# A change to a kernel

A Trainium2 kernel in raw Bass. Each change is traced through the code before it is run; then its result is given, and at the end why.

## The inputs

From the reference program:

~~~python
D_MODEL = 1024
BATCH = 1
SEQ = 256
DEPTH = 2
N_MIXERS = 2
N_META = 16
RWKV_HEAD = 64
RWKV_HEADS = D_MODEL // RWKV_HEAD
DECAY_LORA = max(32, int(round(1.8 * D_MODEL ** 0.5 / 32)) * 32)
AAA_LORA = max(32, int(round(1.8 * D_MODEL ** 0.5 / 32)) * 32)
GATE_LORA = max(32, int(round(0.6 * D_MODEL ** 0.8 / 32)) * 32)
GN_EPS = 64e-5
ATT_HEADS = 16
ATT_KV_HEADS = 4
ATT_HEAD_DIM = D_MODEL // ATT_HEADS
ATT_GROUP = ATT_HEADS // ATT_KV_HEADS
WINDOW = 128
ATT_BLOCK = 128
QKV_WIDTH = (ATT_HEADS + 2 * ATT_KV_HEADS) * ATT_HEAD_DIM
N_BUCKETS = 32
MAX_DISTANCE = 128
N_EXPERTS = 64
TOP_K = 8
N_GROUPS = 8
TOPK_GROUPS = 4
EXPERT_FF = 256
SHARED_FF = 256
ROUTED_SCALE = 2.5
MOE_BLOCK = 256
DEEPNORM_ALPHA = (2 * DEPTH) ** 0.25
DEEPNORM_BETA = (8 * DEPTH) ** -0.25
LN_EPS = 1e-5
N_RWKV_LAYERS = (DEPTH + 1) // 2
N_ATT_LAYERS = DEPTH // 2
kernel_name = 'hybrid_rwkv7_swa_sink_moe_deepnorm'
F32 = jnp.float32
~~~

The reference program's inputs, by name, type and shape:

~~~text
x: float32 [1, 256, 1024]
meta: float32 [16, 1024]
rel_bias: float32 [32, 16]
rwkv_mu: float32 [1, 6, 1024]
rwkv_w0: float32 [1, 1024]
rwkv_w1: float32 [1, 1024, 64]
rwkv_w2: float32 [1, 64, 1024]
rwkv_a0: float32 [1, 1024]
rwkv_a1: float32 [1, 1024, 64]
rwkv_a2: float32 [1, 64, 1024]
rwkv_g1: float32 [1, 1024, 160]
rwkv_g2: float32 [1, 160, 1024]
rwkv_k_k: float32 [1, 1024]
rwkv_k_a: float32 [1, 1024]
rwkv_r_k: float32 [1, 16, 64]
rwkv_w_r: float32 [1, 1024, 1024]
rwkv_w_k: float32 [1, 1024, 1024]
rwkv_w_v: float32 [1, 1024, 1024]
rwkv_w_o: float32 [1, 1024, 1024]
rwkv_lnx_g: float32 [1, 1024]
rwkv_lnx_b: float32 [1, 1024]
attn_w_qkv: float32 [1, 1024, 1536]
attn_b_qkv: float32 [1, 1536]
attn_sinks: float32 [1, 16]
attn_w_o: float32 [1, 1024, 1024]
attn_b_o: float32 [1, 1024]
ln_mix_g: float32 [2, 1024]
ln_mix_b: float32 [2, 1024]
ln_ffn_g: float32 [2, 1024]
ln_ffn_b: float32 [2, 1024]
moe_router: float32 [2, 1024, 64]
moe_bias: float32 [2, 64]
moe_w_gate: float32 [2, 64, 1024, 256]
moe_w_up: float32 [2, 64, 1024, 256]
moe_w_down: float32 [2, 64, 256, 1024]
shared_w_gate: float32 [2, 1024, 256]
shared_w_up: float32 [2, 1024, 256]
shared_w_down: float32 [2, 256, 1024]
~~~

## The kernel

This version passes the check below. Parts that the changes do not touch are left out, as marked.

~~~python
from contextlib import ExitStack
import numpy as np
import concourse.bass as bass
from concourse import mybir
ALU = mybir.AluOpType
ACT = mybir.ActivationFunctionType
AX = mybir.AxisListType
F32 = mybir.dt.float32
I32 = mybir.dt.int32
D = 1024
SEQ = 256
META = 16
T = SEQ + META
P = 128
KC = D // P
TILES = [(0, 128), (128, 128), (256, 16)]
NT = len(TILES)
HEADS = 16
HD = 64
PAIRS = HEADS // 2
CHUNK = 32
BLOCK = 64
QUARTER = T // 4
HALF = 16
NCH = -(-T // CHUNK)
LORA = 64
GLORA = 160
GN_EPS = 64e-5
LN_EPS = 1e-5
EXP_HALF = float(np.exp(-0.5))
ALPHA = float((2 * 2) ** 0.25)
KV = 4
GROUP = HEADS // KV
WINDOW = 128
BUCKETS = 32
QKV = (HEADS + 2 * KV) * HD
E = 64
TOPK = 8
GROUPS = 8
GE = E // GROUPS
TOP_GROUPS = 4
FF = 256
# ... lines 43 to 49 stand in the diff
RING = 6
SLOT = 2048
OUT_OF_RANGE = 65536.0
HIDDEN = -1.0e30
BIASLEN = 2 * T
class Steps:
    def __init__(self, sem, order):
        self.sem, self.first, self.units, n = sem, {}, dict(order), 0
        for name, units in order:
            self.first[name] = n
            n += units
        self.total, self.done = n, 0
    def index(self, name, u=0):
        assert 0 <= u < self.units[name], (name, u)
        return self.first[name] + u
    def at(self, name, u=None):
        return self.sem, self.index(name, self.units[name] - 1 if u is None else u) + 1
    def step(self, name, u=0):
        assert self.index(name, u) == self.done, (name, u, self.index(name, u), self.done)
        self.done += 1
        return self.sem, 1
    def end(self):
        return self.sem, self.total
def t5_one_hot():
    exact = BUCKETS // 2
    d = np.arange(BIASLEN) - (T - 1)
    near = np.maximum(d, 1).astype(np.float32)
    ratio = np.log(near / np.float32(exact)) / np.float32(np.log(128 / exact))
    large = np.minimum(exact + (ratio * (BUCKETS - exact)).astype(np.int32), BUCKETS - 1)
    bucket = np.where(d < exact, np.maximum(d, 0), large)
    out = np.zeros((BUCKETS + 1, 2, BIASLEN), np.float32)
    for plane, hidden in enumerate(((d < 0) | (d >= WINDOW), d < 0)):
        out[np.where(hidden, BUCKETS, bucket), plane, np.arange(BIASLEN)] = 1.0
    return out
def hybrid_trunk(nc, I, out):
    with ExitStack() as ctx:
        def sb(name, shape, dt=F32):
            return ctx.enter_context(nc.sbuf_tensor(name, shape, dt))
        def sem(name):
            return ctx.enter_context(nc.semaphore(name))
        ps = ctx.enter_context(nc.psum_tensor("ps", [P, 8, 512], F32))
        ring = sb("ring", [P, RING, SLOT])
        h = sb("h", [P, NT, D])
        lnrow = sb("lnrow", [P, 2, D])
# ... lines 94 to 100 left out
        headrow = sb("headrow", [P, D])
# ... lines 102 to 106 left out
        before = sb("before", [P, P])
# ... lines 108 to 111 left out
        arena = sb("arena", [P, ARENA])
# ... lines 113 to 123 left out
        routed = [nc.dram_tensor(f"routed{l}", (T * TOPK, D), F32, kind="Internal").ap() for l in range(2)]
        hrows_d = [nc.dram_tensor(f"hrows{l}", (2 * T, D // 2), F32, kind="Internal").ap() for l in range(2)]
# ... lines 126 to 137 left out
        rows_stored = sem("rows_stored")
# ... lines 139 to 167 left out
        def states(t, who, *cs):
            return [s for c in cs if t == 1 for s in state_order(c, who)]
# ... lines 170 to 217 left out
        H_ORDER = [(0, 2, 1), (1, 2, 0)]
        ROW_ORDER = [(0, 0, 1, 2, 1), (1, 1, 0, 2, 0)]
        moe_pe = [Steps(sem(f"route_pe{l}"), [(f"hT{t}", 1 if t == 2 else 2) for t in H_ORDER[l]]
                        + [("lg", 1), ("sT", 1), ("sg0", 1), ("su0", 1), ("pos", 1), ("sg1", 1), ("su1", 1), ("sd", 6)])
                  for l in range(2)]
        moe_act = [Steps(sem(f"route_act{l}"), [(f"hT{t}", 1) for t in H_ORDER[l]] + [("sig", 1), ("sc", 1), ("sg0", 1), ("sg1", 1)]) for l in range(2)]
        moe_dve = [Steps(sem(f"route_dve{l}"),
                         [(f"{n}{t}", 1) for n, t in zip(("hT", "row", "hT", "row", "row"), ROW_ORDER[l])]
                         + [("choice", 1), ("top2", 24), ("gs", 1), ("rank", 5), ("hide", 1), ("mask", 1),
                            ("top8", 3), ("taken", 3), ("sel", 1), ("g0", 1), ("gsum", 1), ("g1", 1), ("g2", 1),
                            ("kr", 1), ("dest", 3), ("posm", 1), ("max", 1), ("maxi", 1), ("sm0", 1), ("sm1", 1),
                            ("sd", 6)]) for l in range(2)]
# ... lines 230 to 316 left out
        shared_loaded = [sem(f"shared_loaded{j}") for j in range(3)]
# ... lines 318 to 382 left out
        S = [view(UX + 9 * 512 + 256 + 512 * i, PAIRS, HD) for i in range(2)]
# ... lines 384 to 387 left out
        x0 = view(UX + 256, NT, D)
        facc = view(2 * 2176, NT, D)
# ... lines 390 to 398 left out
        few_o = [view(UX, D, rows=META), view(25440, D, rows=META)]
# ... lines 400 to 404 left out
        mv = small[:, 220:226].rearrange("p (t s) -> p t s", t=NT)
        std = small[:, 226:229]
        rstd = small[:, 229:232]
        (PW0, PA0, PKK, PKA, PRK, PLG, PLB) = range(7)
        relt_hidden = relt[BUCKETS:BUCKETS + 1, :]
        MIXBUF = {1: 0, 2: 1, 4: 2, 0: 0, 3: 1, 5: 0}
        def tmpN(c):
            return vT[:, c, :]
        def tpos(row, cols):
            return (row, cols.start)
        def param(i, c):
            return par[:, 8 * i + c:8 * i + c + 1]
        block = ctx.enter_context(nc.Block())
        def psum_of(steps, name, u=0):
            return ps[:, steps.index(name, u) % 8, :]
        def bank_free(eng, steps, evac, name, u=0):
            i = steps.index(name, u) - 8
            if i < 0:
                return
            for nm, first in steps.first.items():
                if first <= i < first + steps.units[nm]:
                    eng.wait_ge(*evac(nm, i - first))
        def r_evac(nm, u):
            base = nm.split("_")[0]
            if base == "ba" and int(nm[-1]) != FEW:
                return rv.at(nm.replace("ba", "off"), u)
            if nm in rv.first and (nm not in ra.first):
                return rv.at(nm, u)
            if nm in ("xT", "r", "k", "v", "wh", "w", "ah", "a", "gh", "g", "n2s") or nm.startswith("tr"):
                return ra.at(nm, u)
            if nm == "bon":
                return rv.at("bonus", u)
            if nm == "mean":
                return rv.at("ym", u)
            if nm == "vars":
                return ra.at("std")
            if nm == "var":
                return rv.at(f"yn{u | 3}")
            if nm == "n2":
                return rv.at("kk", u | 3)
            if nm == "fw":
                return ra.at("fw")
            if nm == "o0":
                return rv.at(f"res{u}_0")
# ... lines 449 to 455 stand in the diff
        def a_evac(nm, u):
            if nm in ("qa", "qb", "kf", "fw") or nm.startswith("oT"):
                return aa.at(nm, None if nm == "fw" else u)
            if nm.startswith("sc"):
                return av.at("add" + nm[2:], u)
            if nm.startswith("pt"):
                return aa.at(nm) if u == key_banks(int(nm[2:])) - 1 else av.at(nm)
            if nm.startswith("pv"):
                return av.at("nm" + nm[2:])
            if nm[0] == "o":
                return av.at(f"res{nm[3]}_{nm[1]}")
            return av.at(nm, u)
        def phase_start(eng, *ends):
            for e in ends:
                eng.wait_ge(*e)
        def heads_of(g):
            return [4 * g + i for i in range(4)]
        def block_rows(r):
            return slice(BLOCK * r, BLOCK * r + BLOCK)
        def chunk_rows(j):
            return slice(CHUNK * j, CHUNK * j + CHUNK)
        def hrows(head):
            return slice(HD * (head % 2), HD * (head % 2) + HD)
        scaled_count = nc.gpsimd.alloc_register("scaled_count")
        copied_count, hidden_count = (nc.tensor.alloc_register(n) for n in ("copied_count", "hidden_count"))
        gathered_count = nc.tensor.alloc_register("gathered_count")
        index_count, turned_count = (nc.gpsimd.alloc_register(n) for n in ("index_count", "turned_count"))
        scattered_count = nc.sync.alloc_register("scattered_count")
        mhT = view(0, KC, T)
        macc = view(2176, NT, D)
        stage = view(2176, NT, D)
        xs = [view(at, 4 * P) for at in (5248, 7712, 8224, 29288)]
        xgT = view(5760, KC, SLOTS)
        guc = view(6272, 2 * P)
        silu = view(6528, 2, SLOTS)
        hidT = [view(6656 + 128 * b, 2, SLOTS) for b in range(2)]
        hot = [view(6912 + 384 * b, NT, 2 * SLOTS) for b in range(2)]
        sidx = [view(7680 + b, 1, rows=SLOTS, dt=I32) for b in range(8)]
        gate_s = [view(7688 + b, 1) for b in range(8)]
        gidx = [view(7696 + b, 1, dt=I32) for b in range(8)]
        row_at = view(7704, 1)
        ysc = [view(8736 + 1024 * b, D, rows=SLOTS) for b in range(4)]
        shared_w = [view(8736, SLOT), view(8736 + SLOT, SLOT), view(0, SLOT)]
        iota_s = view(30440, 2, 2 * SLOTS)
# ... lines 500 to 524 left out
        shm = view(16068, 2, T)
        rt = [view(17000, TOPK, D), view(5248, TOPK, D)]
        few = view(25192, D)
# ... lines 528 to 541 left out
        otok = view(18574, 2, D)
        otok_few = view(20622, 2, HD)
        aacc = view(20750, NT, D)
        borow = view(26464, D)
# ... lines 546 to 550 left out
        def rows_of(k):
            return P if BATCHES[k][0] == 2 else TILES[BATCHES[k][0]][1]
# ... lines 553 to 562 left out
        bL, bT_, bS, bC = 5, 6, (7, 1), 5
        def num(e, times=1, add=0, per=1):
            i, k = e
            v = times * (k // per) + add
            return v if isinstance(i, int) else i * (UNROLL * times // per) + v
        def wait(eng, s, value):
            if not isinstance(value, int) or value > 0:
                eng.wait_ge(s, value)
        def early(e, k):
            return isinstance(e[0], int) and e[1] == k
        def plus(e, k):
            return (e[0], e[1] + k)
        def column(array, e, width=1):
            at = num(e, width)
            return array[:, :, at:at + width] if isinstance(at, int) else array[:, :, bass.ds(at, width)]
# ... lines 578 to 582 left out
        def expert_weights(l, at):
            def one(w):
                return w[l][at:at + 1, :, :] if isinstance(at, int) else w[l][bass.ds(at, 1), :, :]
# ... lines 586 to 590 left out
        def mm_pick(dst, hot, vals):
            for t, (_, n) in enumerate(TILES):
# ... lines 593 to 614 left out
        def mm_down(dst, s, hid):
            for j in range(2):
                for half in range(2):
                    mm = nc.tensor.matmul(dst[SLOTS * half:SLOTS * half + SLOTS, :], hid[:, j, :],
                                          slot_of(s)[:, D * j + 512 * half:D * j + 512 * half + 512],
# ... lines 620 to 637 left out
        def sp_expert(sp, L, l, e):
            slots = e_slots(e)
            first = isinstance(e[0], int) and e[1] < SETS
# ... lines 641 to 657 left out
        def pe_expert(pe, L, l, e, this=True):
# ... lines 659 to 670 left out
            if this:
                copied, hidden = num(e, 1, L.base + 1), num(e, 1, L.base)
                if not isinstance(copied, int):
# ... lines 674 to 676 left out
                pe.wait_ge(*moe_dve[l].at("choice"))
# ... lines 678 to 680 left out
            if prev:
# ... lines 682 to 684 left out
                if early(q, 0):
                    pe.wait_ge(*moe_dve[l].at("maxi"))
# ... lines 687 to 690 left out
        def act_expert(act, L, e, this=True):
# ... lines 692 to 719 left out
        def dve_expert(dve, L, e, this=True):
# ... lines 721 to 737 left out
                                        gate_s[q[1] % 8][0:SLOTS], None, ALU.mult).then_inc(L.y_v, 1)
        def pool_gather(pool, L, l, e):
            picked, turned = num(e, 1, L.base + 1), num(plus(e, -4), 1, L.base + 1)
            if not isinstance(picked, int):
                pool.reg_add(index_count, index_count, 1)
                pool.reg_add(turned_count, turned_count, 1)
                picked, turned = index_count, turned_count
            pool.wait_ge(*moe_dve[l].at("choice"))
            if e[1] >= 4:
                pool.wait_ge(L.xt, turned)
            pool.wait_ge(L.index, picked)
            gather(l, xs[e[1] % 4], gidx[e[1] % 8]).then_inc(L.gathered[e[1] % 4], 16)
        def pool_scatter(pool, L, l, e):
            scaled = num(e, 1, L.base + 1)
            if not isinstance(scaled, int):
                pool.reg_add(scaled_count, scaled_count, 1)
                scaled = scaled_count
            pool.wait_ge(*moe_dve[l].at("choice"))
            pool.wait_ge(L.y_a, scaled)
            pool.wait_ge(L.y_v, scaled)
            scatter(l, ysc[e[1] % 4], sidx[e[1] % 8]).then_inc(L.scattered[e[1] % 4], 16)
        def over_experts(eng, body):
            for k in range(HEAD):
                body((0, k))
            with eng.Fori(0, (E - HEAD - TAIL) // UNROLL) as i:
                for j in range(UNROLL):
                    body((i, HEAD + j))
            for k in range(E - TAIL, E):
                body((0, k))
        def ahead(e, k):
            return not isinstance(e[0], int) or e[1] + k < E
        def e_before(e):
            return not isinstance(e[0], int) or e[1] >= 1
        def sp_experts(sp, L, l):
            over_experts(sp, lambda e: sp_expert(sp, L, l, e))
        SPARE_BANK = (7, 2)
        def keep_busy(bank, n):
            for _ in range(n):
                nc.tensor.matmul(ps[:, bank, :], ident[:, :], headrow[:, 0:512], start=True, stop=True)
        def mm_shared(pe, l, name, ks):
            which, half = name[1], int(name[2])
            j = "gu".index(which)
            for k in ks:
                w = shared_w[j][:, FF * k:FF * k + FF].rearrange("p (m j) -> p j m", j=2)
# ... lines 782 to 787 stand in the diff
            keep_busy(SPARE_BANK[1], 1)
            pe_pick(pe, L, (0, 0))
            pe_pick(pe, L, (0, 1))
            pe_pick(pe, L, (0, 2))
            keep_busy(SPARE_BANK[1], 4)
            pe_turn_x(pe, L, l, (0, 0))
            def body(e):
# ... lines 795 to 804 stand in the diff
            act.wait_ge(*moe_pe[l].at(f"sg{half}"))
            nc.scalar.activation(shid[:, half, :], ps[:, bS[0], 0:T], ACT.Silu).then_inc(*moe_act[l].step(f"sg{half}"))
# ... lines 807 to 815 stand in the diff
            over_experts(act, body)
            act_expert(act, L, (0, E), this=False)
        def dve_shared(dve, l, half):
            dve.wait_ge(*moe_act[l].at(f"sg{half}"))
            dve.wait_ge(*moe_pe[l].at(f"su{half}"))
            nc.vector.tensor_tensor(shm[:, half, :], shid[:, half, :], ps[:, bS[1], 0:T], ALU.mult)\
                .then_inc(*moe_dve[l].step(f"sm{half}"))
        def dve_experts(dve, L, l):
            dve_mark(dve, L, (0, 0))
            dve_mark(dve, L, (0, 1))
            dve_index(dve, L, (0, 0))
            dve_mark(dve, L, (0, 2))
            dve_index(dve, L, (0, 1))
            dve_index(dve, L, (0, 2))
            nc.vector.tensor_reduce(most, ps[:, bC, NT * E:NT * E + E], AX.X, ALU.max).then_inc(*moe_dve[l].step("max"))
            dve.wait_ge(*moe_dve[l].at("max"))
# ... lines 832 to 841 stand in the diff
            pool.reg_mov(scaled_count, num((0, HEAD - 2), 1, L.base + 1))
            pool.reg_mov(index_count, num((0, HEAD + 2), 1, L.base + 1))
            pool.reg_mov(turned_count, num((0, HEAD - 2), 1, L.base + 1))
            pool.wait_ge(rows_stored, 16 * 3 * (l + 1))
            pool.wait_ge(cleared, 4 * (l + 1))
            for k in range(3):
                pool_gather(pool, L, l, (0, k))
            def turn(e):
                if ahead(e, 3):
                    pool_gather(pool, L, l, plus(e, 3))
                if e_before(e):
                    pool_scatter(pool, L, l, plus(e, -1))
            over_experts(pool, turn)
            pool_scatter(pool, L, l, (0, E - 1))
        def all_scattered(eng, l):
            for s in main.scattered:
                eng.wait_ge(s, 4 * E * (l + 1))
        SPILLS = range(SLOTS, T, SLOTS)
        def run_spill(eng, l, body, counted=None):
            X = spill[l]
            eng.wait_ge(*moe_dve[l].at("maxi"))
            count = eng.value_load(mosti_of[l][0:1, 0:1], min_val=0, max_val=T)
            for p, first_slot in enumerate(SPILLS):
                with eng.If(count > first_slot):
                    with eng.Fori(0, E) as e:
                        n = e + p * E
                        body(X, e, n, first_slot)
                        if counted is not None:
                            eng.reg_add(counted, counted, 16)
                            eng.wait_ge(*moe_dve[l].at("choice"))
                        eng.wait_ge(X.scattered, n * 16 + 16 if counted is None else counted)
        def sp_spill(sp, l):
            sp.wait_ge(main.down, E * (l + 1))
            def body(X, e, n, first_slot):
                for s, src in zip(range(3), expert_weights(l, e)):
                    sp.dma_start(slot_view(s), src).then_inc(X.weights[s], 16)
            sp.reg_mov(scattered_count, 0)
            run_spill(sp, l, body, scattered_count)
        def pe_spill(pe, l):
            def body(X, e, n, first_slot):
                pe.wait_ge(X.onehot, n + 1)
                mm_pick(ps[:, bV, :], hot[0], values[:, :, bass.ds(e * 3, 3)]).then_inc(X.values, 1)
                pe.reg_add(copied_count, copied_count, 1)
                pe.reg_add(gathered_count, gathered_count, 16)
                pe.wait_ge(*moe_dve[l].at("choice"))
# ... lines 887 to 892 left out
                pe.wait_ge(*moe_dve[l].at("choice"))
# ... lines 894 to 927 left out
        def pool_spill(pool, l):
            def body(X, e, n, first_slot):
                pool.reg_add(scaled_count, scaled_count, 1)
                pool.wait_ge(*moe_dve[l].at("choice"))
                pool.wait_ge(X.index, scaled_count)
                gather(l, xs[0], gidx[0]).then_inc(X.gathered, 16)
                pool.wait_ge(*moe_dve[l].at("choice"))
# ... lines 935 to 945 left out
        def _(sp):
# ... lines 947 to 957 left out
            for l in range(2):
                sp.wait_ge(*(rp.at(f"y_{NCH - 1}") if l == 0 else av.at(f"neg{LAST}")))
                for j, w in enumerate((I["shared_w_gate"], I["shared_w_up"])):
                    sp.dma_start(shared_w[j], w[l].rearrange("(p k) n -> p (k n)", k=KC)).then_inc(shared_loaded[j], 16)
# ... lines 962 to 982 left out
        def _(pool):
# ... lines 984 to 1023 left out
            for j in range(4):
                rows = headrow[32 * j:32 * j + 32, :]
                select(rows, None, ALU.is_ge, 0, -HD, [[1, D]])
                select(rows, None, ALU.is_ge, HD - 1, HD, [[-1, D]])
# ... lines 1028 to 1060 left out
            for l in range(2):
# ... lines 1062 to 1102 left out
                if l == 0:
# ... lines 1104 to 1112 left out
                    for t, (r0, n) in enumerate(TILES):
                        nc.gpsimd.tensor_scalar(aacc[0:n, t, :], h[0:n, t, :], ALPHA, None, ALU.mult)\
# ... lines 1115 to 1120 left out
        def _(pe):
# ... lines 1122 to 1133 left out
            for k in range(KC):
                b = R("xT", k)
                for t, (r0, n) in enumerate(TILES):
                    xv = x0[0:n, t, :].rearrange("p (m k) -> p k m", k=KC)
                    m = nc.tensor.transpose(b[:, r0:r0 + n], xv[:, k, :], ident[0:n, 0:n])
# ... lines 1139 to 1217 left out
            for c in range(C8):
                b = R("g", c)
                mm_(b[:, 0:T], ring[:, s, P * c:P * c + P], ghid[:, 0, :], start=True, stop=False)
                mm_(b[:, 0:T], ring[0:GLORA - P, s, D + P * c:D + P * c + P], ghid[0:GLORA - P, 1, :],
# ... lines 1222 to 1244 left out
            def cross(t, name, lhs, rhs):
                banks = [R(f"{name}_{t}", side) for side in range(2)]
                for pr in range(PAIRS):
                    for r in range(2):
                        cols = slice(P * t + BLOCK * r, P * t + BLOCK * r + BLOCK)
# ... lines 1250 to 1277 left out
            def turn_tokens(t):
                cols = slice(P * t, P * t + P)
# ... lines 1280 to 1450 left out
            for c in range(C8):
                for q in range(4):
                    m = mm_(b[32 * q:32 * q + META, 0:256], yT[:, c, TILES[-1][0]:T],
                            slot3(landed[f"o{q}"][2])[:, c, :], start=(c == 0), stop=(c == C8 - 1))
            m.then_inc(*rp.step("fw"))
            for half in range(2):
                b, w = R(f"o1_{half}"), out_weights(half)
                for c in range(C8):
                    m = mm_(b, yT[:, c, P:2 * P], w[:, :, 256 * c:256 * c + 256], start=(c == 0), stop=(c == C8 - 1))
                m.then_inc(*rp.step(f"o1_{half}"))
            def moe(l, prev_dve):
                st = moe_pe[l]
                for t in H_ORDER[l]:
                    r0, n = TILES[t]
                    if t == H_ORDER[l][-1]:
                        keep_busy(SPARE_BANK[0], 2)
                    pe.wait_ge(*h_ready(l, t))
                    hv = h[0:n, t, :].rearrange("p (m k) -> p k m", k=KC)
                    per = KC if t == 2 else 4
                    for half in range(KC // per):
                        for i in range(per):
                            m = nc.tensor.transpose(ps[:, HT_BANKS[l][t][half], n * i:n * i + n], hv[:, per * half + i, :],
                                                    ident[0:n, 0:n])
                        m.then_inc(*st.step(f"hT{t}", half))
                keep_busy(SPARE_BANK[0], 3)
                pe.wait_ge(*moe_act[l].at(f"hT{H_ORDER[l][-1]}"))
                pe.wait_ge(*moe_dve[l].at(f"hT{[t for t in H_ORDER[l] if t < 2][-1]}"))
                for k in range(KC):
                    for half in range(2):
                        m = mm_(ps[E * half:E * half + E, bL, 0:P + META], router[:, l, k, :],
                                mhT[:, k, P * half:P * half + P + META], start=(k == 0), stop=(k == KC - 1))
                m.then_inc(*st.step("lg"))
                pe.wait_ge(shared_loaded[0], 16 * (l + 1))
                mm_shared(pe, l, "sg0", range(2))
                pe.wait_ge(*moe_act[l].at("sig"))
                nc.tensor.transpose(ps[:, bT_, 0:P], score_T[:, 0:P], ident[:, :])
                nc.tensor.transpose(ps[:, bT_, P:P + E], score_T[E:P, P:2 * P], ident[E:P, E:P]).then_inc(*st.step("sT"))
                mm_shared(pe, l, "sg0", range(2, KC))
                pe.wait_ge(shared_loaded[1], 16 * (l + 1))
                mm_shared(pe, l, "su0", range(KC))
                pe.wait_ge(*moe_dve[l].at("sel"))
                for t in range(NT + 1):
                    for t2 in range(min(t + 1, NT)):
                        k2 = TILES[t2][1]
                        m = mm_(ps[:, bC, E * t:E * t + E], (before if t2 == t else allones)[0:k2, :], sel[0:k2, t2, :],
                                start=(t2 == 0), stop=(t2 == min(t, NT - 1)))
# ... lines 1497 to 1511 stand in the diff
                for half in range(2):
                    mm_(ps[0:META, 5 + half, :], few_sum, few[:, 512 * half:512 * half + 512], start=True,
                        stop=True).then_inc(*end_pe[l].step("few", half))
                for t in range(NT - 1):
                    for k in ON_PE:
                        pe.wait_ge(routed_loaded[t][k // 2], 16 * (l + 1))
                        for half in range(2):
                            m = mm_(ps[:, 2 * t + half, :], ident[:, :], rt[t][:, k, 512 * half:512 * half + 512],
                                    start=(k == ON_PE[0]), stop=(k == ON_PE[-1]))
                            if k == ON_PE[-1]:
                                m.then_inc(*end_pe[l].step(f"sum{t}", half))
            moe(0, rv)
            pe.wait_ge(*end_dve[0].end())
            def G(name, u=0):
                return start(ap, a_evac, name, u)
            for k in range(KC):
                b = G("hT", k)
                for t, (r0, n) in enumerate(TILES):
                    hv = h[0:n, t, :].rearrange("p (m k) -> p k m", k=KC)
                    m = nc.tensor.transpose(b[:, r0:r0 + n], hv[:, k, :], ident[0:n, 0:n])
                m.then_inc(*ap.step("hT", k))
            s = need("qkv4")
            assert need("qkv5") == s + 1
            pe.wait_ge(*av.at("hT"))
            for t in range(NT - 1):
                r0, n = TILES[t]
                b = G("kv", t)
                for k in range(KC):
                    m = mm_(b, ahT[:, k, r0:r0 + n], ring[:, s:s + 2, 256 * k:256 * k + 256], start=(k == 0),
                            stop=(k == KC - 1))
                m.then_inc(*ap.step("kv", t))
            b = G("kvf")
            for k in range(KC):
                for j in range(4):
                    m = mm_(b[32 * j:32 * j + META, 0:P], ahT[:, k, TILES[-1][0]:T],
                            ring[:, s + j // 2, 256 * k + P * (j % 2):256 * k + P * (j % 2) + P],
                            start=(k == 0), stop=(k == KC - 1))
            m.then_inc(*ap.step("kvf"))
            def queries(c):
                s = need(f"qkv{c // 2}")
                name, u = ("qa", c) if c < 2 else ("qb", c - 2)
                b = G(name, u)
                for k in range(KC):
                    m = mm_(b[:, 0:T], slot3(s)[:, k, P * (c % 2):P * (c % 2) + P], ahT[:, k, :], start=(k == 0),
# ... lines 1556 to 1560 left out
            for c in range(2):
                b = G("kf", c)
                for t, (r0, n) in enumerate(TILES):
                    m = mm_(b[:, r0:r0 + n], kvtok[0:n, t, P * c:P * c + P], anti[0:n, P - n:P], start=True, stop=True)
# ... lines 1565 to 1574 left out
            def scores(k):
                t, g = BATCHES[k]
                r0, n = TILES[t]
# ... lines 1578 to 1588 left out
                for i, hd in enumerate(heads_of(g)):
                    b = G(f"sc{k}", i)
                    mm_(b[0:n, 0:w], qT[hrows(hd), hd // 2, r0:r0 + n], kdT[hrows(hd), g, 0:w], start=True,
                        stop=True).then_inc(*ap.step(f"sc{k}", i))
            def turn_probabilities(k):
# ... lines 1594 to 1596 left out
                if t == 2:
                    for u, js in enumerate(((0, 1), (2,))):
                        b = G(f"pt{k}", u)
                        for j in js:
                            kj = TILES[j][1]
# ... lines 1602 to 1613 left out
            def values_of(k):
# ... lines 1615 to 1620 left out
                if t == 2:
                    for i in range(2):
                        for j, (_, kj) in enumerate(TILES):
# ... lines 1624 to 1673 left out
            for c in range(C8):
                for q in range(4):
                    m = mm_(b[32 * q:32 * q + META, 0:256], oT[:, c, TILES[-1][0]:T],
# ... lines 1677 to 1682 left out
        def _(act):
            A_ = nc.scalar.activation
            def got(name, u=0, st=rp):
                act.wait_ge(*st.at(name, u))
                return psum_of(st, name, u)
# ... lines 1688 to 1743 left out
            for t in FULL:
# ... lines 1745 to 1788 left out
                for r in range(2):
                    cols = slice(P * t + BLOCK * r, P * t + BLOCK * r + BLOCK)
# ... lines 1791 to 1801 left out
            def deviation(t, sa, sv):
                n = TILES[t][1]
                act.wait_ge(*sv.at(f"mv_{t}"))
                A_(std[0:n, t:t + 1], mv[0:n, t, 1:2], ACT.Sqrt, bias=eps[0:n, 0:1]).then_inc(*sa.step(f"std{t}"))
            def copy_few(st, sa, dst):
                b = got("fw", 0, st)
# ... lines 1808 to 1814 left out
            def moe(l, prev_dve):
# ... lines 1816 to 1818 left out
                for t in H_ORDER[l]:
                    r0, n = TILES[t]
                    per = KC if t == 2 else 4
                    act.wait_ge(*moe_pe[l].at(f"hT{t}", 0))
                    nc.scalar.copy(mhT[:, 0:per, r0:r0 + n],
                                   ps[:, HT_BANKS[l][t][0], 0:n * per].rearrange("p (c m) -> p c m", c=per))\
                        .then_inc(*sa.step(f"hT{t}"))
                for t in (ROW_ORDER[l][1], ROW_ORDER[l][3], ROW_ORDER[l][4]):
                    r0, n = TILES[t]
                    act.wait_ge(*moe_dve[l].at(f"row{t}"))
                    act.dma_start(rows[r0:r0 + n, :], stage[0:n, t, :]).then_inc(rows_stored, 16)
                act.wait_ge(score_cleared, l + 1)
                act.wait_ge(*moe_pe[l].at("lg"))
                A_(score_T[:, 0:P + META], ps[:, bL, 0:P + META], ACT.Sigmoid).then_inc(*sa.step("sig"))
                act.wait_ge(*moe_dve[l].at("choice"))
# ... lines 1834 to 1838 left out
                for t in (2, 0, 1):
                    n = TILES[t][1]
# ... lines 1841 to 1846 left out
            def bias_rows(dst, t, j, keys, plane, heads):
                first = TILES[t][0] - TILES[j][0] - TILES[j][1] + T + keys.start
                act.dma_start(dst, bass.AP(biasd.tensor, plane * BIASLEN + first,
                                           heads + [[1, keys.stop - keys.start]])).then_inc(bias_loaded, 16)
            real, meta = slice(0, P - META), slice(P - META, P)
            for par in range(2):
# ... lines 1853 to 1856 left out
                bias_rows(rows[:, 1 + P:1 + 2 * P], 2, 1, slice(0, P), 2 * par, heads)
                bias_rows(rows[:, 1 + 2 * P:1 + T], 2, 2, slice(0, META), 2 * par, heads)
                act.dma_start(rows[:, 0:1], bass.AP(I["attn_sinks"].tensor, I["attn_sinks"].offset + par,
                                                    [[2, PAIRS], [0, META], [1, 1]])).then_inc(bias_loaded, 16)
            for t in (1, 0):
# ... lines 1862 to 1864 left out
                if t:
                    bias_rows(hank[t][:, :, 1 + P:1 + 2 * P], t, 1, slice(0, P), 0, every)
# ... lines 1867 to 1922 left out
        def _(dve):
            V = nc.vector
            def got(name, u=0, st=rp):
                dve.wait_ge(*st.at(name, u))
                return psum_of(st, name, u)
# ... lines 1928 to 2011 left out
            def state(c):
                cc = slice(CHUNK * c, min(CHUNK * c + CHUNK, T))
# ... lines 2014 to 2070 left out
            for t in FULL:
# ... lines 2072 to 2115 left out
                for r in range(2):
                    cols = slice(P * t + BLOCK * r, P * t + BLOCK * r + BLOCK)
# ... lines 2118 to 2143 left out
            def normalise(sv, sa, acc, t, add):
                n = TILES[t][1]
                for half in range(2):
                    if t < NT - 1 or not half:
                        add(half, slice(512 * half, 512 * half + 512) if t < NT - 1 else slice(0, D))\
                            .then_inc(*sv.step(f"res{half}_{t}"))
                        dve.wait_ge(*sv.at(f"res{half}_{t}"))
                    V.bn_stats(stat[0:n, t, 6 * half:6 * half + 6], acc[:, 512 * half:512 * half + 512])\
                        .then_inc(*sv.step(f"st{half}_{t}"))
# ... lines 2153 to 2164 left out
            for t in (0, 2, 1):
                n = TILES[t][1]
                def add(half, cs):
# ... lines 2168 to 2172 left out
                    return V.scalar_tensor_tensor(out=facc[0:n, t, cs], in0=h[0:n, t, cs], scalar=ALPHA, in1=projected,
# ... lines 2174 to 2176 left out
            def moe(l):
                st = moe_dve[l]
                sp_ = moe_pe[l]
                def fin(ins, name, u=0):
                    ins.then_inc(*st.step(name, u))
                    dve.wait_ge(*st.at(name, u))
                def to_feature_rows(t):
                    r0, n = TILES[t]
                    dve.wait_ge(*moe_pe[l].at(f"hT{t}", 1))
                    V.tensor_copy(mhT[:, 4:KC, r0:r0 + n],
                                  ps[:, HT_BANKS[l][t][1], :].rearrange("p (c m) -> p c m", c=4))                        .then_inc(*st.step(f"hT{t}"))
                def stage_rows(t):
                    n = TILES[t][1]
                    dve.wait_ge(*h_ready(l, t))
                    V.tensor_copy(stage[0:n, t, :].rearrange("p (k m) -> p k m", k=KC),
                                  h[0:n, t, :].rearrange("p (m k) -> p k m", k=KC)).then_inc(*st.step(f"row{t}"))
# ... lines 2193 to 2197 left out
                dve.wait_ge(*moe_pe[l].at("sT"))
                fin(V.tensor_tensor(choice, ps[:, bT_, 0:NT * E].rearrange("p (t e) -> p t e", t=NT),
                                    rbias[:, l, :].unsqueeze(1).to_broadcast([P, NT, E]), ALU.add), "choice")
                for t in range(NT):
                    for g in range(GROUPS):
                        V.max(top2[:, t, 8 * g:8 * g + 8], choice[:, t, GE * g:GE * g + GE])\
                            .then_inc(*st.step("top2", GROUPS * t + g))
                dve.wait_ge(*st.at("top2"))
                t2 = top2.rearrange("p t (g k) -> p t g k", k=8)
                fin(V.tensor_tensor(gsc, t2[:, :, :, 0], t2[:, :, :, 1], ALU.add), "gs")
                dve.wait_ge(route_consts, l + 1)
                other = gsc.unsqueeze(2).to_broadcast([P, NT, GROUPS, GROUPS])
                own = gsc.unsqueeze(3).to_broadcast([P, NT, GROUPS, GROUPS])
                fin(V.tensor_tensor(cmp1, other, own, ALU.is_gt), "rank", 0)
                fin(V.tensor_tensor(cmp2, other, own, ALU.is_equal), "rank", 1)
                fin(V.tensor_tensor(cmp2.rearrange("p t g k -> p t (g k)"), cmp2.rearrange("p t g k -> p t (g k)"),
                                    tie.rearrange("p g k -> p (g k)").unsqueeze(1)
                                    .to_broadcast([P, NT, GROUPS * GROUPS]), ALU.mult), "rank", 2)
                fin(V.tensor_tensor(cmp1, cmp1, cmp2, ALU.add), "rank", 3)
                fin(V.tensor_reduce(grank, cmp1, AX.X, ALU.add), "rank", 4)
                fin(V.tensor_scalar(grank, grank, TOP_GROUPS - 0.5, HIDDEN, ALU.is_gt, ALU.mult), "hide")
                hb = grank.rearrange("p t g -> p (t g)").unsqueeze(2).to_broadcast([P, NT * GROUPS, GE])
                fin(V.tensor_tensor(masked.rearrange("p t (g e) -> p (t g) e", e=GE),
                                    choice.rearrange("p t (g e) -> p (t g) e", e=GE), hb, ALU.add), "mask")
                for t in range(NT):
                    V.max(top8[:, t, :], masked[:, t, :]).then_inc(*st.step("top8", t))
                for t in range(NT):
                    dve.wait_ge(*st.at("top8", t))
                    V.match_replace(taken[:, t, :], top8[:, t, :], masked[:, t, :], 2 * HIDDEN)\
                        .then_inc(*st.step("taken", t))
                dve.wait_ge(*st.at("taken"))
                fin(V.tensor_tensor(sel, taken, masked, ALU.not_equal), "sel")
                dve.wait_ge(*moe_act[l].at("sc"))
                fin(V.tensor_tensor(gate, score, sel, ALU.mult), "g0")
                fin(V.tensor_reduce(gsum, gate, AX.X, ALU.add), "gsum")
                fin(V.reciprocal(grec, gsum), "g1")
                v3 = values.rearrange("p t (e c) -> p t e c", c=3)
                fin(V.scalar_tensor_tensor(out=v3[:, :, :, 1], in0=gate, scalar=SCALE,
                                           in1=grec.unsqueeze(2).to_broadcast([P, NT, E]), op0=ALU.mult,
                                           op1=ALU.mult), "g2")
                fin(V.tensor_tensor_scan(krank.rearrange("p t e -> p (t e)"), restart,
                                         sel.rearrange("p t e -> p (t e)"), 0.0, ALU.mult, ALU.add), "kr")
                for t in range(NT):
                    V.scalar_tensor_tensor(out=v3[:, t, :, 0], in0=krank[:, t, :], scalar=dest8[:, t:t + 1],
                                           in1=sel[:, t, :], op0=ALU.add, op1=ALU.subtract).then_inc(*st.step("dest", t))
                dve.wait_ge(*moe_pe[l].at("pos"))
                fin(V.scalar_tensor_tensor(out=posm, in0=ps[:, bC, 0:NT * E].rearrange("p (t e) -> p t e", t=NT),
# ... lines 2245 to 2257 stand in the diff
                for half in range(2):
                    dve.wait_ge(*end_pe[l].at("few", half))
                    cs = slice(512 * half, 512 * half + 512)
                    V.tensor_tensor(macc[0:META, NT - 1, cs], macc[0:META, NT - 1, cs], ps[0:META, 5 + half, :],
                                    ALU.add).then_inc(*es.step("few", half))
                dve.wait_ge(*es.at("few"))
                dve.wait_ge(ln_loaded, 32 * (2 + 2 * l))
                def norm_tile(t):
                    n = TILES[t][1]
                    acc = macc[0:n, t, :]
                    for half in range(2):
                        V.bn_stats(stat[0:n, t, 6 * half:6 * half + 6], acc[:, 512 * half:512 * half + 512])\
                            .then_inc(*es.step(f"st{half}_{t}"))
                    dve.wait_ge(*es.at(f"st1_{t}"))
                    V.bn_aggr(mv[0:n, t, :], stat[0:n, t, :]).then_inc(*es.step(f"mv_{t}"))
                    dve.wait_ge(*es.at(f"mv_{t}"))
                    V.scalar_tensor_tensor(out=acc, in0=acc, scalar=mv[0:n, t, 0:1], in1=lnrow[0:n, 0, :],
                                           op0=ALU.subtract, op1=ALU.mult).then_inc(*es.step(f"sub_{t}"))
                    dve.wait_ge(*end_act[l].at(f"std{t}"))
                    V.reciprocal(rstd[0:n, t:t + 1], std[0:n, t:t + 1]).then_inc(*es.step(f"rec_{t}"))
                    dve.wait_ge(*es.at(f"rec_{t}"))
                    V.scalar_tensor_tensor(out=h[0:n, t, :], in0=acc, scalar=rstd[0:n, t:t + 1], in1=lnrow[0:n, 1, :],
                                           op0=ALU.mult, op1=ALU.add).then_inc(*es.step(f"out_{t}"))
                norm_tile(NT - 1)
                for t in range(NT - 1):
                    acc = macc[:, t, :]
                    u = 0
                    def add(k):
                        dve.wait_ge(routed_loaded[t][k // 2], 16 * (l + 1))
                        if u:
                            dve.wait_ge(*es.at(f"sum{t}", u - 1))
                        V.tensor_tensor(acc, acc, rt[t][:, k, :], ALU.add).then_inc(*es.step(f"sum{t}", u))
                    for k in ON_DVE_FIRST:
                        add(k)
                        u += 1
                    dve.wait_ge(*es.at(f"sum{t}", u - 1))
                    for half in range(2):
                        dve.wait_ge(*end_pe[l].at(f"sum{t}", half))
                        cs = slice(512 * half, 512 * half + 512)
                        V.tensor_tensor(acc[:, cs], acc[:, cs], ps[:, 2 * t + half, :], ALU.add)\
                            .then_inc(*es.step(f"sum{t}", u))
                        u += 1
                    for k in ON_DVE_LAST:
                        add(k)
# ... lines 2302 to 2370 left out
            for t in (1, 2, 0):
                n = TILES[t][1]
                def add(half, cs):
# ... lines 2374 to 2378 left out
                    return V.tensor_tensor(aacc[0:n, t, cs], aacc[0:n, t, cs], projected, ALU.add)
# ... lines 2380 to 2387 left out
def kernel(**inputs):
# ... lines 2389 to 2399 left out
    out = nc.dram_tensor("out_0", (1, SEQ, D), _mybir.dt.float32, kind="ExternalOutput").ap()
# ... lines 2401 to 2403 left out
~~~

## The check

Each version is built for the chip and then run in the instruction-level simulator with its race detector on. The run must end, and the outputs must be finite and agree with the reference within bounds. A version can fail by a data race, a semaphore race, a deadlock, NaN or inf, wrong values, a read of memory that it has not written, or a refusal by the build. The simulator fills memory that was never written with NaN and refuses most reads of bytes that still belong to an earlier tile.

## Change 1, to the kernel above

~~~diff
--- before.py
+++ after.py
@@ -43,7 +43,7 @@
 SCALE = 2.5
 SLOTS = 64
 UNROLL = 8
-HEAD = 5
+HEAD = 13
 TAIL = 3
 ARENA = 30956
 SETS = 4
@@ -449,7 +449,6 @@
             if nm in ("o1_0", "o1_1"):
                 return rv.at(f"res{nm[3]}_1")
             return ra.at(nm, u)
-        SD_BANKS = (7, 1, 0, 2, 3, 4)
         HT_BANKS = (((0, 1), (3, 4), (2,)), ((0, 1), (2, 3), (4,)))
         def h_ready(l, t):
             return (rv, av)[l].at(f"out_{t}")
@@ -782,6 +781,16 @@
                 m = nc.tensor.matmul(ps[:, bS[j], 0:T], w[:, half, :], mhT[:, k, :], start=(k == 0), stop=(k == KC - 1))
                 if k == KC - 1:
                     m.then_inc(*moe_pe[l].step(name))
+        def mm_shared_down(pe, l, u):
+            r0, n = TILES[u // 2]
+            pe.wait_ge(*moe_dve[l].at("sm1"))
+            pe.wait_ge(shared_loaded[2], 16 * (l + 1))
+            if u >= 2:
+                pe.wait_ge(*moe_dve[l].at("sd", u - 2))
+            for j in range(2):
+                m = nc.tensor.matmul(ps[0:n, bS[u % 2], :], shm[:, j, r0:r0 + n],
+                                     shared_w[2][:, D * j + 512 * (u % 2):][:, 0:512], start=(j == 0), stop=(j == 1))
+            m.then_inc(*moe_pe[l].step("sd", u))
         def pe_experts(pe, L, l):
             pe.reg_mov(copied_count, num((0, HEAD - 1), 1, L.base + 1))
             pe.reg_mov(hidden_count, num((0, HEAD - 1), 1, L.base))
@@ -795,10 +804,13 @@
                 pe_expert(pe, L, l, e)
                 if early(e, 0):
                     pe.wait_ge(*moe_act[l].at("sg0"))
-                if early(e, 2):
+                if early(e, 4):
                     pe.wait_ge(*moe_dve[l].at("sm0"))
-                if isinstance(e[0], int) and e[1] < 4:
-                    mm_shared(pe, l, ("sg1", "su1")[e[1] // 2], range(KC // 2 * (e[1] % 2), KC // 2 * (e[1] % 2) + KC // 2))
+                if isinstance(e[0], int) and e[1] < 8:
+                    mm_shared(pe, l, ("sg1", "su1")[e[1] // 4], range(2 * (e[1] % 4), 2 * (e[1] % 4) + 2))
+                if early(e, 10) or early(e, 11) or early(e, 12):
+                    for u in (2 * e[1] - 20, 2 * e[1] - 19):
+                        mm_shared_down(pe, l, u)
             over_experts(pe, body)
             pe_expert(pe, L, l, (0, E), this=False)
         def act_silu(act, l, half):
@@ -807,9 +819,9 @@
         def act_experts(act, L, l):
             def body(e):
                 act_expert(act, L, e)
-                if early(e, 2):
+                if early(e, 4):
                     act_silu(act, l, 1)
-                if early(e, 4):
+                if early(e, 8):
                     act.wait_ge(*moe_pe[l].at("su1"))
                     act.dma_start(shared_w[2], I["shared_w_down"][l].rearrange("(p j) n -> p (j n)", j=2))\
                         .then_inc(shared_loaded[2], 16)
@@ -832,10 +844,24 @@
             nc.vector.tensor_copy(mosti_of[l], most).then_inc(*moe_dve[l].step("maxi"))
             dve_shared(dve, l, 0)
             dve_copy_xt(dve, L, (0, 0))
+            def shared_out(u):
+                r0, n = TILES[u // 2]
+                cs = slice(512 * (u % 2), 512 * (u % 2) + 512)
+                dve.wait_ge(*moe_pe[l].at("sd", u))
+                nc.vector.scalar_tensor_tensor(out=macc[0:n, u // 2, cs], in0=h[0:n, u // 2, cs], scalar=ALPHA,
+                                               in1=ps[0:n, bS[u % 2], :], op0=ALU.mult, op1=ALU.add)\
+                    .then_inc(*moe_dve[l].step("sd", u))
             def body(e):
+                if early(e, 11) or early(e, 12):
+                    dve.wait_ge(rows_stored, 16 * 3 * (l + 1))
+                    shared_out(2 * e[1] - 22)
+                    shared_out(2 * e[1] - 21)
                 dve_expert(dve, L, e)
-                if early(e, 4):
+                if early(e, 8):
                     dve_shared(dve, l, 1)
+                if early(e, 12):
+                    shared_out(4)
+                    shared_out(5)
             over_experts(dve, body)
             dve_expert(dve, L, (0, E), this=False)
         def pool_experts(pool, L, l):
@@ -1497,15 +1523,7 @@
                 m.then_inc(*st.step("pos"))
                 set_main(l)
                 pe_experts(pe, main, l)
-                pe.wait_ge(*moe_dve[l].at("sm1"))
-                pe.wait_ge(shared_loaded[2], 16 * (l + 1))
                 pe.wait_ge(main.index, main.base + E)
-                for u in range(6):
-                    r0, n = TILES[u // 2]
-                    for j in range(2):
-                        m = mm_(ps[0:n, SD_BANKS[u], :], shm[:, j, r0:r0 + n],
-                                shared_w[2][:, D * j + 512 * (u % 2):][:, 0:512], start=(j == 0), stop=(j == 1))
-                    m.then_inc(*st.step("sd", u))
                 pe_spill(pe, l)
                 pe.wait_ge(*moe_dve[l].end())
                 pe.wait_ge(few_loaded, 16 * (l + 1))
@@ -2245,13 +2263,6 @@
                                            scalar=1.0, in1=sel, op0=ALU.add, op1=ALU.mult), "posm")
                 set_main(l)
                 dve_experts(dve, main, l)
-                for u in range(6):
-                    r0, n = TILES[u // 2]
-                    cs = slice(512 * (u % 2), 512 * (u % 2) + 512)
-                    dve.wait_ge(*moe_pe[l].at("sd", u))
-                    V.scalar_tensor_tensor(out=macc[0:n, u // 2, cs], in0=h[0:n, u // 2, cs], scalar=ALPHA,
-                                           in1=ps[0:n, SD_BANKS[u], :], op0=ALU.mult, op1=ALU.add)\
-                        .then_inc(*st.step("sd", u))
                 dve.wait_ge(*st.at("sd"))
                 dve_spill(dve, l)
                 es = end_dve[l]
~~~

### Trace

1. The hunks, in order.
   - `HEAD` goes from 5 to 13.
   - `SD_BANKS` is removed.
   - `mm_shared_down` is added. It writes banks `bS` = 7 and 1, reads `shm` and `shared_w[2]`, waits `sm1`, `shared_loaded[2]` and `sd`, and steps the PE `sd`.
   - In `pe_experts`, `sg1` and `su1` are spread over bodies 0 to 7 at two k each, the `sm0` wait moves to body 4, and the down products go to bodies 10 to 12.
   - In `act_experts`, the silu moves to body 4 and the `shared_w[2]` load to body 8.
   - In `dve_experts`, `shared_out` writes `macc` in bodies 11 and 12, and `sm1` moves to body 8.
   - Both tail blocks after the experts go. From PE this drops the `sm1` and `shared_loaded[2]` waits there, which reappear in `mm_shared_down`.

2. Loop counts. (64 - 13 - 3) / 8 = 6 exactly; before it was 56 / 8 = 7. The loop covers 13..60 and the tail 61..63. The slot index is `e[1] % 8` or `% 4` with `e[1]` = 13 + j, and each trip adds 8, so slots agree. Pool registers: `scaled_count` starts at num((0, 11)) + 1 = base + 12. The first loop body scatters expert 12, adds 1 and needs base + 13. `index_count` starts at base + 16; the first gather is expert 16 and needs base + 17. `turned_count` starts at base + 12 and needs 16 - 4 + 1 = 13. All follow `HEAD`.

3. Step order. PE order is `sg1, su1, sd`: `sg1` steps at k = 7 in body 3, `su1` at k = 7 in body 7, and `sd` 0..5 in bodies 10, 11, 12. DVE order is `sm0, sm1, sd`: body 8, then 0,1 in body 11, 2,3 and 4,5 in body 12. The asserts in `Steps.step` hold.

4. Can the down products deadlock? PE body 11 issues u = 2, which waits DVE `sd` 0. DVE produces that at the start of its body 11, after `dve_expert(10)`, and besides the `rows_stored` wait it needs only PE `sd` 0 from body 10. PE body 12 waits `sd` 2 and 3, which DVE produces at the start of its body 12, needing PE `sd` 2 and 3 from body 11. DVE's `shared_out(4)` needs PE body 12, which does not need that result. The printed lines show no cycle here.

5. PSUM banks 7 and 1. `sg1` overwrites bank 7 after the wait for ACT `sg0`. `su1` overwrites bank 1 at body 4 after `sm0`. Down product u = 0 uses bank 7 after `sm1`, which itself waited ACT `sg1`, bank 7's reader; u = 1 uses bank 1, whose reader is `sm1`. Reuse at u ≥ 2 waits `sd` u - 2. The expert bank assignments are left out, so use of 7 or 1 by other expert work cannot be checked beyond bodies 0 to 3, where the old code already held them.

6. `shared_w[2]` = `view(0, SLOT)` lies over `mhT`, columns 0..2175. Its load waits `su1`, the last reader of `mhT`. That closes it. `macc` = `view(2176, ...)` is the same bytes as `stage`, which the row DMAs read; the new wait `rows_stored, 16 * 3 * (l + 1)` stands before `shared_out(0)` on DVE and asks for all three DMAs in full.

7. `shared_w[0]` and `shared_w[1]`. These are `view(8736, SLOT)` and `view(8736 + SLOT, SLOT)`, columns 8736..10783 and 10784..12831. `ysc = [view(8736 + 1024 * b, D, rows=SLOTS) for b in range(4)]` covers 8736..12831 too, on partitions 0..63. What part of the weights does each `ysc` slot hold? `mm_shared` reads `shared_w[j][:, FF * k:FF * k + FF]`, 256 columns per k. So:
   - `ysc[0]` is gate k 0..3, and `ysc[1]` is gate k 4..7.
   - `ysc[2]` is up k 0..3, and `ysc[3]` is up k 4..7.

8. When is `ysc[b]` written? The DVE line scales with `gate_s[q[1] % 8]` and increments `L.y_v`. Each engine closes with a single extra call `(0, E), this=False`, and `pe_expert` has its second part under `if prev`. So q is e - 1: expert 0's output is produced in body 1 and written to `ysc[0]` by ACT and DVE. Pool's `scatter(l, ysc[e[1] % 4], ...)` after `y_a` and `y_v` confirms the slot.

9. Old order. Body 0 reads gate k 0..3, body 1 gate k 4..7, body 2 up k 0..3, body 3 up k 4..7. Body e thus reads exactly the bytes of `ysc[e]`, and the down product of expert e is issued in PE body e + 1, behind those reads. Matmuls complete in program order by the Trainium skill's TensorE page, so whoever waits for that down product writes after the reads. The overlay needed no further wait.

10. New order: `range(2 * (e[1] % 4), 2 * (e[1] % 4) + 2)`. Body 0 reads gate k 0,1; body 1 reads k 2,3; body 2 reads k 4,5; body 3 reads k 6,7; bodies 4..7 read the up weights. In PE body 1, `pe_expert(1)` issues expert 0's down product first, and only then come gate k 2,3, columns 9248..9759. Expert 0's scaled output covers 8736..9759. The writers are released by the down product, which now precedes the reads. Does a later wait hold them off? The printed waits in body 1 name none: `sg0` is at body 0 and `sm0` at body 4.

11. Further on it gets worse. `ysc[1]` (gate k 4..7) is written from body 2, while k 6,7 are read in body 3. `ysc[2]` is written from body 3, before up k 0..3 are read in bodies 4 and 5. `ysc[3]` is written from body 4, before up k 4..7 in bodies 6 and 7. Half-1 shared sums would then take expert outputs as weights.

12. Could an unseen wait in `act_expert` or `dve_expert` (left out) protect it? A wait there for `sg1`, completed at PE body 3, would hold ACT or DVE in body 1, and PE would likely stall on the hidden or turned data. The old layout needed no such wait, and the diff adds none.

13. Weighing. Counts, step order, PSUM reuse, `macc` and `shared_w[2]` hold as far as printed. The overlay of `ysc` on the shared weights is broken by halving the pace of the reads. The first meeting is ACT's or DVE's write of `ysc[0]` against PE's read of gate k 2,3 in body 1, with nothing printed ordering them. Wrong values would follow, but the race detector should report first. Forecast: a data race in SBUF.

Verdict before the run: it fails with a data race (chance of passing: 5 in 100).

### Result

The version failed with a data race.

~~~text
RaceCondition: Single-core race (core 0)
WRITE(arena) without proper synchronization with prior op READ(arena) which is PE instruction #2712, but this WRITE is only synchronized with PE instructions through #2711.
Prior Instruction I-5178 :  PE Matmult out=[dt.float32@ps_set+3584:[[4096, 128], [1, 272]]] in=[dt.float32@arena_set+544:[[30956, 128], [1, 272]], dt.float32@arena_set+9249:[[30956, 128], [2, 128]]] start_tensor_calc=False stop_tensor_calc=False tile_size=(128, 128) tile_position=(0, 0) 
Current Instruction I-9482 : ACT Activation wait:S[index_ready]>=1 out=[dt.float32@arena_set+9248:[[30956, 64], [1, 512]]] in=[dt.float32@ps_set+264704:[[4096, 64], [1, 512]], 0, dt.float32@arena_set+1988872:[[30956, 64], [1, 1]], 0] func=ActivationFunctionType.Copy  update:S[y_scaled_act]++1
~~~

## Trying a fix

Step 10 found it: PE's `sg1` read at 9249 is gate k 2 in body 1, and ACT's write at 9248 is the second half of `ysc[0]`. Later slots, step 11, need the same cure: each body must read all four k before the next expert's down product.

~~~diff
--- before.py
+++ after.py
@@ -805,8 +805,8 @@
                 if early(e, 0):
                     pe.wait_ge(*moe_act[l].at("sg0"))
-                if early(e, 4):
+                if early(e, 2):
                     pe.wait_ge(*moe_dve[l].at("sm0"))
-                if isinstance(e[0], int) and e[1] < 8:
-                    mm_shared(pe, l, ("sg1", "su1")[e[1] // 4], range(2 * (e[1] % 4), 2 * (e[1] % 4) + 2))
+                if isinstance(e[0], int) and e[1] < 4:
+                    mm_shared(pe, l, ("sg1", "su1")[e[1] // 2], range(KC // 2 * (e[1] % 2), KC // 2 * (e[1] % 2) + KC // 2))
                 if early(e, 10) or early(e, 11) or early(e, 12):
                     for u in (2 * e[1] - 20, 2 * e[1] - 19):
~~~

Body e again reads exactly the columns of `ysc[e]` before expert e's down product in body e + 1, and the `sm0` wait again precedes `su1` in bank 1. Step order is unchanged, and the silu, `sm1` and down products stay later in the head. The remaining risk is left-out code: another user of banks 7 and 1 up to body 12, or an overlay on `shid` or `shm`, which now live longer. That risk looks moderate to small. Chance of passing: 84 in 100.

The patched version passed the check.

The run confirms the order of weight reads and expert outputs; the patched version was not run on a chip. The patch cures the fault and gives up the spread of `sg1` and `su1` over eight bodies. "before the next expert's down product" should name expert e's, issued in body e + 1. "reads exactly the columns of `ysc[e]`" is too wide: `sg1` and `su1` take half 1 alone, every second column of that range, on all 128 partitions, while `ysc[e]` has 64. `shm` does not "now live longer": its last read stood after the experts and is now in body 12. The risks named in left-out code were guesses.

## Why change 1 failed

The deciding rule comes from the code's layout: the product that releases a write to `ysc[e]` must be issued after the last read of the shared weights beneath it, unless another wait of the writer covers that read. Before the change, the four k per body kept that order, and in-order matmul completion, from the Trainium skill's TensorE page, made the wait on that product cover them. Nothing orders the pair on a chip either, so wrong sums are possible there (not run).

The trace in hindsight. The forecast was right. Steps 9 and 10 decided it, and their order of reads and writes holds. Step 9's "exactly the bytes of `ysc[e]`" is too wide: the message's `[2, 128]` shows that the read takes every second column, and it spans 128 partitions against the 64 of `ysc[e]`. Step 13's "ACT's or DVE's write of `ysc[0]`" is too wide: the run shows ACT's half; only the end of DVE's line is printed, and it likely writes the other half, 8736 to 9247, over k 0,1, which body 0 had read. Step 8's "Each engine closes with a single extra call" is also too wide: PE, ACT and DVE make that call, while SP makes none and Pool closes with `pool_scatter(pool, L, l, (0, E - 1))`; its conclusion about `ysc[0]` stands. Steps 5, 8 and 12 rested on left-out expert bodies. The failing run settles step 12's doubt for the ACT write: no hidden wait orders it. That run did not reach the later overlaps of step 11. The patched version passed with the silu, `sm1` and the down products in the change's later bodies, so giving back the pace of the weight reads, with the `sm0` wait that goes with it, was enough. A wait of the writers for the reads was not tried.

To carry over. When reads of a loaded buffer are spread over more loop bodies, check which later outputs share its columns and whether the product that releases each write is still issued after the last read of those columns; if not, the writer needs another wait that covers that read.
